# A change to a kernel

A Trainium2 kernel in Tile. Each change is traced through the code before it is run; then its result is given, and at the end why.

## The inputs

From the reference program:

~~~python
D_MODEL = 1024
BATCH = 1
SEQ = 256
DEPTH = 2
MEM_TOKENS = 256
HEAD_DIM = 64
ROPE_THETA = 500000.0
PARTIAL_ROT = HEAD_DIM // 4
Q_BLOCK = 128
RMS_EPS = 1e-6
LN_EPS = 1e-5
DSA_HEADS = 8
DSA_TOPK = 256
IDX_HEADS = 4
IDX_DIM = 64
MLA_HEADS = 8
MLA_Q_RANK = 384
MLA_KV_RANK = 256
MLA_NOPE = 64
MLA_ROPE = 32
MLA_V = 64
DIFF_HEADS = 4
DIFF_DIM = 64
SGU_CHUNK = 128
SGU_GROUPS = 8
SGU_WIDTH = 512
MEM_HEADS = 4
MEM_DIM = 128
N_BRANCH = 5
BRANCH_WIDTH = 512
SPLIT_SIZES = (
    DSA_HEADS * HEAD_DIM, HEAD_DIM, HEAD_DIM,
    IDX_HEADS * IDX_DIM, IDX_DIM, IDX_HEADS,
    MLA_Q_RANK, MLA_KV_RANK, MLA_ROPE,
    2 * DIFF_HEADS * DIFF_DIM, 2 * DIFF_HEADS * DIFF_DIM, DIFF_HEADS * 2 * DIFF_DIM,
    SGU_WIDTH, SGU_WIDTH,
    MEM_HEADS * MEM_DIM,
    N_BRANCH * BRANCH_WIDTH,
    N_BRANCH * D_MODEL,
)
IN_WIDTH = sum(SPLIT_SIZES)
DEPTH_2 = 1
D_MIX = D_MODEL
GLA_HEADS = 4
GLA_DV = (D_MIX // 2) // GLA_HEADS
GLA_DK = GLA_DV // 2
GLA_GATE_RANK = 16
def setup_inputs(seed=0):
    out = dict(first_inputs(seed))
    for name, value in second_inputs(seed + 1).items():
        if name != "x":
            out[name + "_2"] = value
    return out
def setup_inputs(seed=0):
    import zlib
    import numpy as np
    out = dict(_drawn_inputs(seed))
    spreads = {}
    factors = {'mla_q_norm_g': 8.0,
     'mla_kv_norm_g': 3.812,
     'diff_norm_g': 6.499,
     'sgu_ln_g': 7.255,
     'sgu_ln_b': 7.552,
     'sgu_b': 5.286,
     'mem_norm_g': 8.0,
     'b_gla_gate_2': 3.174,
     'g_gla_out_2': 3.339}
    for name, (base, spread) in spreads.items():
        noise = np.random.default_rng([zlib.crc32(name.encode()), seed]).standard_normal(out[name].shape)
        drawn = base * np.exp(spread * noise) if base else spread * noise
        out[name] = __import__('jax').numpy.asarray(drawn.astype(out[name].dtype))
    for name, factor in factors.items():
        out[name] = (out[name] * factor).astype(out[name].dtype)
    return out
~~~

## The kernel

This version passes the check below. Parts that the changes do not touch are left out, as marked.

~~~python
import math
from collections import deque
from contextlib import ExitStack, nullcontext
import concourse.bass as bass
import concourse.tile as tile
from concourse import mybir
from concourse._compat import with_exitstack
F32 = mybir.dt.float32
F32R = mybir.dt.float32r
BF = mybir.dt.bfloat16
I32 = mybir.dt.int32
AF = mybir.ActivationFunctionType
OP = mybir.AluOpType
AX = mybir.AxisListType
S, D, DEPTH = 256, 1024, 2
COL = dict(aq=0, ak=512, bcq=964, bckv=1348, cq=1636, ck=2148, cv=2660, du=3172, dv=3684,
           eq=4196, gate=4708, merge=7268)
RMS_EPS, LN_EPS = 1e-6, 1e-5
# ... lines 19 to 43 left out
def block_kernel(ctx: ExitStack, tc: tile.TileContext, a, out):
    nc = tc.nc
    V, A, T, G, SY = nc.vector, nc.scalar, nc.tensor, nc.gpsimd, nc.sync
# ... lines 47 to 52 left out
    drm = ctx.enter_context(tc.tile_pool(name="drm", bufs=1, space=bass.MemoryType.DRAM))
# ... lines 54 to 59 left out
    def slot(shape):
        n = 1
        for s in shape[1:]:
            n *= s
        t = big.tile([128, 1024], F32, tag="slot", name=nm("t"))
        v = t[:shape[0], :n]
        if len(shape) == 3:
            v = v.rearrange("p (a b) -> p a b", a=shape[1])
        elif len(shape) == 4:
            v = v.rearrange("p (a b c) -> p a b c", a=shape[1], b=shape[2])
        return v
    def work(shape, tag="wk", dt=F32, bufs=None):
        n = 1
        for s in shape[1:]:
            n *= s
        own = tag in ("gains0", "gains1", "mb0", "mb1", "q0", "gg")
        t = wrk.tile([128, n if own else 512], dt, tag=tag if own else "wk", name=nm("w"),
                     bufs=(bufs or 1) if own else WK)
        v = t[:shape[0], :n]
        if len(shape) == 3:
            v = v.rearrange("p (a b) -> p a b", a=shape[1])
        return v
    def small(n=8):
        return sml.tile([128, 8], F32, tag="sm", name=nm("s"), bufs=24)[:, :n]
# ... lines 84 to 92 left out
    def mbank(shape=(128, 512)):
        return bank(pm, "pm", shape)
# ... lines 95 to 105 left out
    def urgent(f):
# ... lines 107 to 112 left out
    def behind(key, on=True):
        return tc.issue_after(marks[key].ins) if on and key in marks else nullcontext()
    marks = {}
    def csl(c):
        return slice(c * 512, (c + 1) * 512)
    def tsl(t):
        return slice(t * 128, (t + 1) * 128)
# ... lines 120 to 125 left out
    x = [slot([128, D]), slot([128, D])]
    xin = a["x"].rearrange("b s d -> (b s) d")
    def load_x(c, n=512):
        for c0 in range(c * 512, c * 512 + 512, n):
            for t in range(2):
                SY.dma_start(x[t][:, c0:c0 + n], xin[tsl(t), c0:c0 + n])
# ... lines 132 to 136 left out
    posi = cst.tile([2, 128], I32, name="posi")
# ... lines 138 to 160 left out
    for b, z in ((0, slice(64, 128)), (1, slice(0, 64))):
# ... lines 162 to 166 left out
    def gains_t(i):
        r0, n = ((0, 16), (16, NROW - 16))[i]
        ps = bbank([128, 512])
        T.transpose(ps[:, :n], gains[i][:n, :], ident[:n, :n])
        return V.tensor_copy(gT[:, r0:r0 + n], ps[:, :n])
    pin(gains_t(0))
    def gcol(name, i):
        return gT[:, ROW[name] + i:ROW[name] + i + 1]
    def rsqrt(v, n):
        y, u, w = small(n), small(n), small(n)
        V.tensor_scalar(u, v, -0.5, None, op0=OP.mult)
        V.tensor_scalar(y.bitcast(I32), v.bitcast(I32), -0.5, 1597463007.0, op0=OP.mult, op1=OP.add)
        for _ in range(3):
            if n == 1:
                V.scalar_tensor_tensor(w, y, u, y, op0=OP.mult, op1=OP.mult)
            else:
                V.tensor_tensor(w, y, y, OP.mult)
# ... lines 184 to 189 stand in the diff
        return rsqrt(v, n)
    def angles():
        yield
        pf = small(8)
        posf = cst.tile([2, 128], F32, name="posf")
        V.tensor_copy(posf, posi)
        ps = bbank([128, 512])
        T.transpose(ps[:, :2], posf, ident[:2, :2])
        V.tensor_copy(pf[:, :2], ps[:, :2])
        for _ in range(3):
            yield
        W = 96
        ang = cst.tile([128, 2, 48], F32, name="ang")
        for t in range(2):
            V.tensor_scalar(ang[:, t, :], invf, pf[:, t:t + 1], None, op0=OP.mult)
# ... lines 205 to 248 left out
    def run_until(name):
        while name not in done:
            moved = [ln.step() for ln in lanes]
            assert any(moved) or name in done, name
    later, both = [], []
    def defer(fn, halves):
        later.append([halves, fn])
    def half(k):
        for e in later:
            e[0] -= 1
        ready = [e for e in later if e[0] <= 0]
        later[:] = [e for e in later if e[0] > 0]
        for e in ready:
            e[1]()
        if k == 0 or both:
            lanes[0].step()
        if k == 1 or both:
            lanes[1].step()
            lanes[2].step()
# ... lines 268 to 285 stand in the diff
                       ap=[[ld, 128], [128 * ld, nk], [1, n]])
    def run_stream():
        W, P = {}, {}
        N = len(pieces)
        def load(i):
            src, nk, n = pieces[i][:3]
            w = wts.tile([128, 4, 512], F32, tag="w", name=nm("wt"))
            v = w.rearrange("p a b -> p (a b)")[:, :nk * n].rearrange("p (a b) -> p a b", a=nk)
            if i == 0:
                for k in range(nk):
                    q = A if k < 2 else SY
                    q.dma_start(v[:, k, :], bass.AP(tensor=src.tensor, offset=src.offset + k * src.ap[1][0],
                                                    ap=[src.ap[0], src.ap[2]]))
                A.activation(first_act, ones[:, 0:1], AF.Copy)
            else:
                SY.dma_start(v, src)
            W[i] = v
        def split(i, by_k=False):
            _, nk, n, fn, _, raw, _ = pieces[i]
# ... lines 305 to 308 left out
            hi = wts.tile([128, 4, 512], F32R, tag="hi", name=nm("wh"), bufs=LOOK + 1)
            lo = wts.tile([128, 4, 512], F32R, tag="lo", name=nm("wl"), bufs=LOOK + 1)
            hv, lv = (z.rearrange("p a b -> p (a b)")[:, :nk * n] for z in (hi, lo))
            wv = w.rearrange("p a b -> p (a b)")
            def part(k, m, on):
                ks = slice(k * n, min(k + m, nk) * n)
                pin(A.activation(hv[:, ks], wv[:, ks], AF.Copy), on)
# ... lines 316 to 319 left out
            with behind(("xn", 1), id(pieces[i]) in after_norm):
                for k in range(0, nk, 2):
                    part(k, 2, pieces[i] in pinned)
        first_act = small(1)
# ... lines 324 to 336 left out
        pinned.extend(pieces[1:LOOK + 1])
# ... lines 338 to 347 left out
        for i in range(N):
# ... lines 349 to 352 left out
            _, nk, n, fn, pre, raw, late = pieces[i]
# ... lines 354 to 363 left out
    def mm_tok(ps, xo, k0, hi, lo, nk, n, first, last, t):
        for i in range(nk):
            xh = xo.hi[:, k0 + i, tsl(t)]
            T.matmul(ps[:, :n], xh, hi[:, i, :n], start=first and i == 0, stop=False)
            T.matmul(ps[:, :n], xh, lo[:, i, :n], start=False, stop=False)
        for i in range(nk):
            T.matmul(ps[:, :n], xo.lo[:, k0 + i, tsl(t)], hi[:, i, :n], start=False,
                     stop=last and i == nk - 1)
    def mm_by_k(ps, xo, hi, lo):
        for i in range(4):
            for t in range(2):
                xh, xl = xo.hi[:, i, tsl(t)], xo.lo[:, i, tsl(t)]
# ... lines 376 to 378 left out
    def mm_tr(ps2, xo, hi, lo, nk, first, last, evac):
        for c in range(4):
            ps = ps2[c // 2][:, c % 2, :]
            for i in range(nk):
                wh, wl = hi[:, i, c * 128:(c + 1) * 128], lo[:, i, c * 128:(c + 1) * 128]
                xh, xl = xo.hi[:, i, :], xo.lo[:, i, :]
                T.matmul(ps, wh, xh, start=first and i == 0 and c % 2 == 0, stop=False,
# ... lines 386 to 392 left out
    def chunk(ap, ops, c0, n, evac, r0=0, pre=None, post=None):
        st = {}
        for j, xo in enumerate(ops):
            last = j == len(ops) - 1
            def fn(hi, lo, j=j, last=last):
                xo = ops[j]
                xo = xo() if callable(xo) else xo
                if j == 0:
                    st["ps"] = [mbank(), mbank()]
                for t in range(2):
                    mm_tok(st["ps"][t], xo, 0, hi, lo, 4, n, j == 0, last, t)
# ... lines 404 to 408 left out
            piece(wsrc(ap, r0 + j * 512, 4, c0, n), 4, n, fn, pre if j == 0 else None)
    def chunk_by_tile(ap, ops, c0, n, evac, pre=None, post=None, mid=None):
        st = {}
        def f0(hi, lo):
            st["w"] = hi, lo
            st["ps"] = [mbank(), mbank()]
            assert 0 in ops[0]().filled
            mm_tok(st["ps"][0], ops[0](), 0, hi, lo, 4, n, True, False, 0)
            half(0)
        def f1(hi, lo):
            w = [st["w"], (hi, lo)]
            mm_tok(st["ps"][0], ops[1](), 0, hi, lo, 4, n, False, True, 0)
# ... lines 421 to 424 left out
            for j in range(2):
                assert 1 in ops[j]().filled
                mm_tok(st["ps"][1], ops[j](), 0, *w[j], 4, n, j == 0, j == 1, 1)
# ... lines 428 to 432 left out
        piece(wsrc(ap, 0, 4, c0, n), 4, n, f0, pre)
        piece(wsrc(ap, 512, 4, c0, n), 4, n, f1, late=True)
    def chunk_pair(ap, ops, cols, evacs, pres=None, post=None, rows=(0, 512), by_tile=False, by_k=False):
        st = {}
        pres = pres or {}
        def mm(j, q, t, hi, lo):
            n = cols[q][1]
            mm_tok(st[q][t], ops[j](), 0, hi, lo, 4, n, j == 0, j == 1, t)
            if j == 1:
                evacs[q](t, st[q][t][:, :n])
        for j in range(2):
            for q, (c0, n) in enumerate(cols):
                def fn(hi, lo, j=j, q=q):
                    if j == 0:
                        st[q] = [mbank(), mbank()]
# ... lines 448 to 454 left out
                    elif q == 0:
# ... lines 456 to 464 left out
                piece(wsrc(ap, rows[j], 4, c0, n), 4, n, fn, pres.get((j, q)), late=by_tile and j == 1 and q == 1)
    def chunk_tr(ap, ops, c0, evac, post=None, pre=None):
        st = {}
        for j, xo in enumerate(ops):
            last = j == len(ops) - 1
            def fn(hi, lo, j=j, last=last):
                xo = ops[j]
                xo = xo() if callable(xo) else xo
                if j == 0:
                    st["ps"] = [mbank([128, 2, 256]), mbank([128, 2, 256])]
                mm_tr(st["ps"], xo, hi, lo, 4, j == 0, last, evac)
# ... lines 476 to 478 left out
            piece(wsrc(ap, j * 512, 4, c0, 512), 4, 512, fn, pre if j == 0 else None)
    def transpose4(src, n=4, w=128):
        ps = bbank([w, n, 128])
# ... lines 482 to 484 left out
    def to_operand(src, t, xo, n=4, g=None, scale=None, k0=0):
        ps = transpose4(src, n)
        hi, lo = xo.hi[:, k0:k0 + n, tsl(t)], xo.lo[:, k0:k0 + n, tsl(t)]
        if g is not None:
            for i in range(n):
                A.activation(hi[:, i, :], ps[:, i, :], AF.Copy, scale=g(i))
# ... lines 491 to 493 left out
        else:
            A.activation(hi, ps, AF.Copy, scale=scale or 1.0)
            V.scalar_tensor_tensor(lo, ps, scale or 1.0, hi.bitcast(F32), op0=OP.mult, op1=OP.subtract)
    def to_operand_g(srcs, xo, n, g, step=None):
        for i0 in range(0, n, 2):
# ... lines 499 to 503 left out
            for i in ks:
                pk = ps[:, 2 * (i - i0):2 * (i - i0) + 2, :].rearrange("p a b -> p (a b)")
                pin(A.activation(xo.hi[:, i, :], pk, AF.Copy, scale=g(i)), step)
                pin(V.scalar_tensor_tensor(xo.lo[:, i, :], pk, g(i), xo.hi[:, i, :].bitcast(F32),
# ... lines 508 to 510 left out
            if step and i0 == 0 and xo is E["x"][0]:
                warming(2)
    def to_operand_mod(src, t, xo, am, bm, k0):
        tmp = work([128, 4, 128])
        hi, lo = xo.hi[:, :, tsl(t)], xo.lo[:, :, tsl(t)]
        for b in range(2):
            ps = transpose4(src[:, b * 256:(b + 1) * 256], 2)
            for k in range(2):
                i = 2 * b + k
                sc, bi = am[:, k0 + i:k0 + i + 1], bm[:, k0 + i:k0 + i + 1]
                if b:
                    V.tensor_scalar(tmp[:, i, :], ps[:, k, :], sc, bi, op0=OP.mult, op1=OP.add)
                else:
                    A.activation(tmp[:, i, :], ps[:, k, :], AF.Identity, scale=sc, bias=bi)
        A.activation(hi, tmp, AF.Copy)
        V.tensor_tensor(lo, tmp, hi.bitcast(F32), OP.subtract)
    def stacked(dst, ps):
        n = ps.shape[1]
        for b in range(2):
            own, other = (slice(64 * c, 64 * c + 64) for c in (b, 1 - b))
            to = slice(n * b, n * b + n)
            A.activation(dst[own, to, :], ps[own], AF.Copy)
            V.tensor_tensor(dst[other, to, :], ps[own], dst[own, to, :].bitcast(F32), OP.subtract)
    def stacked_mm(ps, q, hi, lo):
        T.matmul(ps, q, hi, start=True, stop=False)
        T.matmul(ps, q, lo, start=False, stop=True)
    def padded(dst, ps, scale=1.0):
        n = ps.shape[1]
        for b in range(2):
            own = slice(64 * b, 64 * b + 64)
            A.activation(dst[own, n * b:n * b + n, :], ps[own], AF.Copy, scale=scale)
    def sumsq(dst, src):
# ... lines 543 to 546 left out
        return A.activation(j, src, AF.Square, accum_out=dst)
    def attention(units, finish, nheads, dv, d=1):
# ... lines 549 to 554 left out
        def soft(u, heads):
# ... lines 556 to 559 left out
            mx, rs, sm = small(nh), small(nh), small(nh)
            p = work([128, nh, nk])
            bias = u.get("bias")
            if bias is not None:
                for k in range(nh):
                    V.tensor_tensor_reduce(out=p[:, k, :], in0=ps[:, k, :], in1=bias(k), scale=-u["scale"],
                                           scalar=3.0e38, op0=OP.add, op1=OP.min, accum_out=mx[:, k:k + 1])
                for k in range(nh):
                    A.activation(p[:, k, :], p[:, k, :], AF.Exp, bias=mx[:, k:k + 1], scale=-1.0,
                                 accum_out=sm[:, k:k + 1])
            else:
                V.reduce_max(mx, ps, AX.X)
                V.tensor_scalar(mx, mx, u["scale"], -1.0, op0=OP.mult, op1=OP.mult)
                for k in range(nh):
                    A.activation(p[:, k, :], ps[:, k, :], AF.Exp, bias=mx[:, k:k + 1], scale=u["scale"],
                                 accum_out=sm[:, k:k + 1])
# ... lines 576 to 584 left out
        def s2(i):
# ... lines 586 to 594 left out
            if nh * nb == 4:
                A.activation(pt[:, 0:2], ps[:, 0:2], AF.Copy)
# ... lines 597 to 600 left out
        def s3(i):
# ... lines 602 to 605 left out
            if t not in opsum:
                opsum[t] = obank([128, nheads, dv])
                st["rs", t] = small(nheads) if rs is not None else None
# ... lines 609 to 632 left out
    def evac_scaled(dst, t, ps, rstd):
        A.activation(dst, ps, AF.Copy, scale=rstd[:, t:t + 1])
    E = {}
    def mem_pre():
        mt = E["mem"]
        ss = small(4)
        for t in range(2):
            for c in range(2):
                sumsq(ss[:, 2 * t + c:2 * t + c + 1], mt[t][:, c * 512:(c + 1) * 512])
        s2 = small(2)
        V.tensor_reduce(s2, ss.rearrange("p (a b) -> p a b", a=2), AX.X, OP.add)
        r = rstd_of(s2, 2, D)
# ... lines 645 to 653 left out
    def load_mem():
        E["mem"] = [slot([128, D]), slot([128, D])]
        for t in range(2):
            SY.dma_start(E["mem"][t], a["mem"].rearrange("b s d -> (b s) d")[tsl(t), :])
    def mem_kv(l, post=None):
        w = a["mem_w_kv"][l]
        ops = [lambda: E["memT"][0], lambda: E["memT"][1]]
        def ek(b, ps):
            if b:
                A.activation(E["memK", l][:, 2:4, :], ps, AF.Copy)
            else:
                E["memK", l] = slot([128, 4, 256])
                V.tensor_copy(E["memK", l][:, 0:2, :], ps)
        def ev(t, ps):
            if t == 0:
                E["memV", l] = slot([128, 2, 512])
            A.activation(E["memV", l][:, t, :], ps, AF.Copy)
        chunk_tr(w, ops, 0, ek, pre=(lambda: run_until("memT")) if l == 0 else None)
        chunk(w, ops, 512, 512, ev, post=post)
    def layer(l, h):
# ... lines 674 to 676 left out
        def entry():
            L["r"] = E["r"]
            L["rh"] = small(2)
            V.tensor_scalar(L["rh"], L["r"], 0.5, None, op0=OP.mult)
        def tok(name, c0, n, post=None, pre=None):
            def evac(t, ps):
                if t == 0:
                    L[name] = slot([128, 2, n])
                evac_scaled(L[name][:, t, :], t, ps, L["r"])
            return (c0, n), evac
        def sgu():
            wr = slot([128, 8, 128])
# ... lines 689 to 693 left out
            mv = small(4)
# ... lines 695 to 698 left out
            var = small(2)
            V.tensor_scalar(var, mv[:, 1:4:2], LN_EPS, None, op0=OP.add)
            rs = rsqrt(var, 2)
# ... lines 702 to 709 left out
            wt = slot([128, 8, 128])
# ... lines 711 to 715 left out
            o = slot([128, 2, 512])
            for q in range(2):
                z = bbank([128, 4, 128])
                gs = slice(q * 256, (q + 1) * 256)
                for g in range(4):
                    c0 = (4 * q + g) * 64
                    T.matmul(z[:, g, :], wt[:, 4 * q + g, :], dv[:, :, c0:c0 + 64], start=True, stop=True)
                bT = gT[:, ROW["sgub"] + 8 * l + 4 * q:ROW["sgub"] + 8 * l + 4 * q + 4]
                tmp = work([128, 4, 128])
                V.tensor_tensor(tmp, z, bT[:, :, None].to_broadcast([128, 4, 128]), OP.add)
                for t in range(2):
                    V.tensor_tensor(o[:, t, gs].rearrange("p (a b) -> p a b", a=4), tmp[:, :, t * 64:(t + 1) * 64],
# ... lines 728 to 731 left out
        def mem_attn():
            o = slot([128, 2, 512])
            sc = small(2)
            V.tensor_scalar(sc, L["r"], 128 ** -0.5, None, op0=OP.mult)
            eT, kt, vt = L["eT"], E["memK", l], E["memV", l]
            def score(ps, hh, t, nk):
                T.matmul(ps, eT[:, hh, tsl(t)], kt[:, hh, :], start=True, stop=True)
            units = [dict(t=t, heads=hs, outs=hs, nk=256, score=score, scale=sc[:, t:t + 1],
# ... lines 740 to 744 left out
        def dsa_prep():
# ... lines 746 to 756 left out
            q1, i1, ks = (slot(d).bitcast(F32R) for d in ([128, 8, 128], [128, 4, 128], [128, 4, 256]))
            yield
            for t in range(2):
# ... lines 760 to 768 left out
                A.activation(ks[:, 0:2, tsl(t)], ps[:, 0:2, :], AF.Copy)
                V.tensor_tensor(ks[:, 2:4, tsl(t)], ps[:, 0:2, :], ks[:, 0:2, tsl(t)].bitcast(F32), OP.subtract)
# ... lines 771 to 777 left out
            wi = small(8)
# ... lines 779 to 781 left out
            for t in range(2):
                nk = 128 * (t + 1)
                acc = work([128, nk], "acc")
# ... lines 785 to 795 left out
                for hh in range(4):
                    V.scalar_tensor_tensor(acc, R[hh % 2][:, hh // 2, :], wi[:, 4 * t + hh:4 * t + hh + 1], prev,
                                           op0=OP.mult, op1=OP.add)
                    prev = acc
                yield
                for r in range(TOPK // 8):
                    m8 = small(8)
                    V.max(m8, acc)
                    V.match_replace(acc, m8, acc, GONE)
                    if r % 2 == 1:
                        yield
                V.tensor_scalar(acc, acc, -3.0e38, MASK, op0=OP.is_gt, op1=OP.mult)
                mb[t] = work([128, nk], f"mb{t}", dt=BF, bufs=1)
                V.tensor_tensor(mb[t], acc, cmf[:, 256 - nk:], OP.add)
# ... lines 810 to 812 left out
        def dsa_attn():
            q0, q1, ks, mb = L["dsa"]
            a2 = L["a2"]
            o = slot([128, 2, 512])
# ... lines 817 to 822 left out
            units = [dict(t=t, heads=hs, outs=hs, nk=128 * (t + 1), score=score, scale=64 ** -0.5,
# ... lines 824 to 831 left out
        def diff_prep():
# ... lines 833 to 842 left out
            e2, nl = small(2), small(1)
# ... lines 844 to 848 left out
            kT = slot([128, 4, 256])
            for t in range(2):
                padded(qz[:, :, tsl(t)], transpose4(cq[:, t, :]))
                ps = transpose4(ck[:, t, :])
                V.tensor_copy(kT[:, :, tsl(t)], ps)
# ... lines 854 to 856 left out
        def diff_attn():
            kT, nl, dg = L["diff"]
            cv = L["cv"]
            o = slot([128, 2, 512])
            def score(ps, hh, t, nk):
                T.matmul(ps, qz[:, 4 * (hh % 2) + hh // 2, tsl(t)], kT[:, hh // 2, 0:nk], start=True, stop=True)
            def combine(p, rs, nk):
                nd = p[0].shape[1]
                pc = work([128, nd, nk])
                neg = small(nd)
# ... lines 867 to 872 left out
            def fin(t, ps, rs):
                ss = small(4)
                ov = o[:, t, :].rearrange("p (a b) -> p a b", a=4)
                A.activation(ov, ps, AF.Copy)
                for i in range(4):
                    sumsq(ss[:, i:i + 1], ov[:, i, :])
                r = rstd_of(ss, 4, 128)
# ... lines 880 to 882 left out
            units = [dict(t=t, heads=[2 * i for i in os_], heads2=[2 * i + 1 for i in os_], outs=os_,
                          nk=128 * (t + 1), score=score, scale=64 ** -0.5, bias=causal(t),
# ... lines 885 to 890 left out
        def mla_prep():
            cq, kv = L["bcq"], L["bckv"]
            ss = small(4)
            for t in range(2):
                sumsq(ss[:, t:t + 1], cq[:, t, :])
                sumsq(ss[:, 2 + t:3 + t], kv[:, t, 0:256])
            v = small(4)
            V.tensor_scalar(v[:, 0:2], ss[:, 0:2], 1.0 / 384, RMS_EPS, op0=OP.mult, op1=OP.add)
            V.tensor_scalar(v[:, 2:4], ss[:, 2:4], 1.0 / 256, RMS_EPS, op0=OP.mult, op1=OP.add)
            L["mr"] = rsqrt(v, 4)
# ... lines 901 to 908 left out
        def mla_up():
            L["mqT"], L["mkT"], L["mv"] = {}, {}, None
            for hf in range(2):
                st = {}
                def fq(hi, lo, hf=hf):
                    q = slot([128, 2, 384])
                    L["mq", hf] = q
                    ps = [mbank(), mbank()]
                    for t in range(2):
                        mm_tok(ps[t], L["cqT"], 0, hi, lo, 3, 384, True, True, t)
                        A.activation(q[:, t, :], ps[t][:, :384], AF.Copy, scale=L["mr"][:, t:t + 1])
# ... lines 920 to 923 left out
                def fk(hi, lo, hf=hf):
                    if hf == 0:
                        L["mv"] = slot([128, 2, 512])
                    k = slot([128, 2, 384])
                    L["mk", hf] = k
                    ps = [mbank(), mbank()]
                    for t in range(2):
                        mm_tok(ps[t], L["ckvT"], 0, hi, lo, 2, 512, True, True, t)
                        pv = ps[t].rearrange("p (h d) -> p h d", h=4)
                        kk = k[:, t, :].rearrange("p (h d) -> p h d", h=4)
                        A.activation(kk[:, :, 0:64], pv[:, :, 0:64], AF.Copy, scale=L["mr"][:, 2 + t:3 + t])
# ... lines 935 to 943 left out
                piece(wsrc(uq, 0, 3, hf * 384, 384), 3, 384, fq,
                      (lambda: run_until(("mla", l))) if hf == 0 else None)
                piece(wsrc(ukv, 0, 2, hf * 512, 512), 2, 512, fk)
        def mla_tr(hf, src, dst):
# ... lines 948 to 951 left out
            L[dst][hf] = slot([96, 4, 256])
            for t in range(2):
                ps = transpose4(v[:, t, :], 4, 96)
                if t:
                    A.activation(L[dst][hf][:, :, tsl(t)], ps, AF.Copy)
                else:
                    V.tensor_copy(L[dst][hf][:, :, tsl(t)], ps)
# ... lines 959 to 961 left out
        def mla_attn():
            o = slot([128, 2, 512])
            def score(ps, hh, t, nk):
                T.matmul(ps, L["mqT"][hh // 4][:, hh % 4, tsl(t)], L["mkT"][hh // 4][:, hh % 4, 0:nk], start=True,
                         stop=True)
            units = [dict(t=t, heads=hs, outs=hs, nk=128 * (t + 1), score=score, scale=96 ** -0.5, bias=causal(t),
# ... lines 968 to 974 left out
        def segment(n, pos, last=False):
            key = ("og", n, l)
            def egate(t, ps):
                if t == 0:
                    L["g", n] = slot([128, 2, 512])
                th = work([128, 512])
                A.activation(th, ps, AF.Tanh, scale=L["rh"][:, t:t + 1])
# ... lines 982 to 984 left out
            def og():
                while ("o", n, l) not in done:
                    yield
                xo = Operand()
                L["og", n] = xo
# ... lines 990 to 994 left out
                for t in range(2):
                    to_operand(o[:, t, :], t, xo)
# ... lines 997 to 999 left out
            for j in range(2):
                def emerge(t, ps, j=j):
                    if t == 0:
                        L["th", j] = slot([128, 2, 512])
                    A.activation(L["th", j][:, t, :], ps, AF.Tanh, scale=L["rh"][:, t:t + 1])
                chunk(w_in, ops, COL["merge"] + 1024 * n + 512 * j, 512, emerge)
            for j in range(2):
                def fb(hi, lo, j=j):
                    if pos == 0 and j == 0:
                        mixed.extend([slot([128, D]), slot([128, D])])
                    if last and j == 1:
                        defer(lambda: mixT(0), 1)
                    for t in range(2):
                        ps = mbank()
                        mm_tok(ps, L["og", n], 0, hi, lo, 4, 512, True, True, t)
# ... lines 1015 to 1017 left out
                        else:
                            tmp = work([128, 512])
                            V.scalar_tensor_tensor(tmp, L["th", j][:, t, :], 1.0, ps, op0=OP.add, op1=OP.mult)
                            V.tensor_tensor(m, m, tmp, OP.add)
                        half(t)
                piece(wsrc(a["w_branch"][l, n], 0, 4, j * 512, 512), 4, 512, fb,
                      (lambda: run_until(key)) if j == 0 else None)
        def mixT(j):
            if j == 0:
                if l == DEPTH - 1:
                    B["fg"] = slot([128, D])
                    G.dma_start(B["fg"], bc_row(a["final_norm_g"], D))
                L["mT"] = [Operand(), Operand()]
            for t in range(2):
                to_operand(mixed[t][:, j * 512:(j + 1) * 512], t, L["mT"][j], scale=0.25)
        def eo(c):
            def f(t, ps):
                if c == 0 and t == 0 and l + 1 < DEPTH:
                    E["ss"] = small(8)
# ... lines 1037 to 1046 left out
        first = len(pieces)
# ... lines 1048 to 1055 left out
        def ee(b, ps):
            if b:
                A.activation(L["eT"][:, 2:4, :], ps, AF.Copy)
            else:
                L["eT"] = slot([128, 4, 256])
# ... lines 1061 to 1081 left out
        spread(first + 4, [lambda q=q: ada(q) for q in ADA[l]])
    def next_x(t, c, l, halves):
        hc = x[t][:, c * 512:(c + 1) * 512]
        def rest():
            to_operand(hc, t, E["x"][c], g=lambda i: gcol("norm", 8 * l + 4 * c + i))
            defer(lambda: row_stats(t, c, l), 1)
        defer(rest, halves)
    def row_stats(t, c, l):
        pin(sumsq(E["ss"][:, 2 * t + c:2 * t + c + 1], x[t][:, c * 512:(c + 1) * 512]), l == 0)
        if t == 1 and c == 1:
            s2 = small(2)
            V.tensor_reduce(s2, E["ss"][:, :4].rearrange("p (a b) -> p a b", a=2), AX.X, OP.add)
            E["r"] = rstd_of(s2, 2, D)
    B = {}
    @urgent
    def hand_over(t, c):
# ... lines 1098 to 1100 left out
        with behind(("xn", 0), t == 1):
            row_norms(t, c)
    def row_norms(t, c):
        hc = x[t][:, c * 512:(c + 1) * 512]
        m = mean_so_far(("m", t), hc, c)
        V.tensor_tensor(hc, hc, B["fg"][:, c * 512:(c + 1) * 512], OP.mult)
        if c:
            q = small(1)
            V.scalar_tensor_tensor(q, m, RMS_EPS, B["y", t], op0=OP.mult, op1=OP.add)
            B["y", t] = q
        v = mean_so_far(("y", t), hc, c, 0.0)
        if c == 0:
            return
        r = rsqrt(v, 1)
        defer(modulated(t, r, B["x"], B["am"], B["bm"], lambda: V.tensor_scalar(
            x[t], x[t], rsqrt(m, 1), None, op0=OP.mult)), 3 - t)
    def mean_so_far(key, src, c, eps=RMS_EPS):
        ss, v = small(1), small(1)
        sumsq(ss, src)
        if c:
            V.scalar_tensor_tensor(v, ss, 1.0 / D, B[key], op0=OP.mult, op1=OP.add)
        else:
            V.tensor_scalar(v, ss, 1.0 / D, eps, op0=OP.mult, op1=OP.add)
        B[key] = v
        return v
    def modulated(t, r, xo, am, bm, then=None):
        xn = slot([128, D])
# ... lines 1128 to 1130 left out
        marks["xn", t] = ins
        def rest():
            with tc.high_priority(offset=SOONER):
                for c in range(2):
                    to_operand_mod(xn[:, c * 512:(c + 1) * 512], t, xo[c], am, bm, 4 * c)
                    xo[c].filled.add(t)
                if then:
                    then()
        return rest
    adaT = cst.tile([128, 48], F32, name="adaT")
    adaR = [cst.tile([16, 128], F32, name=f"adaR{i}") for i in range(2)]
    def modulation(gname, q0):
        for q in range(4):
            run_until(("ada", q0 + q))
        ps = bbank([128, 16])
        T.transpose(ps, adaR[q0 // 6], ident[:16, :16])
        cols = slice(4 * q0, 4 * q0 + 16)
        V.tensor_tensor(adaT[:, cols], ps, gT[:, ROW["bada"]:ROW["bada"] + 48][:, cols], OP.add)
        am = small(8)
# ... lines 1150 to 1152 left out
    def silu_c():
        th = small(8)
        c = gT[:, ROW["c"]:ROW["c"] + 8]
        A.activation(th, c, AF.Tanh, scale=0.5)
        B["c"] = cst.tile([128, 8], F32, name="cact")
        V.scalar_tensor_tensor(th, th, 1.0, c, op0=OP.add, op1=OP.mult)
        V.tensor_scalar(B["c"], th, 0.5, None, op0=OP.mult)
    def ada(q, gate=None):
        st = {}
        for j in range(2):
            def fn(w, j=j):
                if j == 0:
                    st["acc"] = work([128, 512])
                acc = st["acc"]
                for i in range(4):
                    k = 4 * j + i
                    if k == 0:
                        V.tensor_scalar(acc, w[:, i, :], B["c"][:, 0:1], None, op0=OP.mult)
                    else:
                        V.scalar_tensor_tensor(acc, w[:, i, :], B["c"][:, k:k + 1], acc, op0=OP.mult, op1=OP.add)
                if j == 1:
                    lanes[2].add(fin())
            def fin():
                acc = st["acc"]
                for _ in range(3):
                    yield
                hi, lo = work([128, 512]).bitcast(F32R), work([128, 512]).bitcast(F32R)
                A.activation(hi, acc, AF.Copy)
                V.tensor_tensor(lo, acc, hi.bitcast(F32), OP.subtract)
                for _ in range(2):
                    yield
                ps = bbank([128, 512])
                T.matmul(ps, ones_r, hi, start=True, stop=False)
                T.matmul(ps, ones_r, lo, start=False, stop=True)
                if gate is None:
                    row = work([1, 512])
                    V.tensor_copy(row, ps[0:1, :])
                    G.dma_start(adaR[q // 6][4 * (q % 6):4 * (q % 6) + 4, :], row)
                else:
                    name, c = gate
                    if c == 0:
                        B[name] = slot([128, D])
                    br = B[name][:, c * 512:(c + 1) * 512]
                    G.dma_start(br, bc_row(a["b_ada_2"][0, q * 512:(q + 1) * 512], 512))
                    V.tensor_tensor(br, ps, br, OP.add)
                done.add(("ada", q))
                yield
            piece(wsrc(a["w_ada_2"][0], j * 512, 4, q * 512, 512), 4, 512, fn, raw=True)
    def bias_rows():
# ... lines 1202 to 1206 left out
        ps = bbank([8, 384])
        T.matmul(ps, rb, oh, start=True, stop=True)
# ... lines 1209 to 1213 left out
        B["rows"] = drm.tile([128, 8 * 384], F32, name="biasrows")
        G.dma_start(B["rows"], bass.AP(tensor=d.tensor, offset=d.offset, ap=[[0, 128], [1, 8 * 384]]))
        yield
    def bias_prep():
        B["bias"] = [slot([128, 4, 256]), slot([128, 4, 256])]
        d = B["rows"][0:1, :]
# ... lines 1220 to 1226 left out
    def moba_attn():
# ... lines 1228 to 1230 left out
        o = slot([128, 2, 512])
        def score(ps, hh, t, nk):
            T.matmul(ps, qz[:, 4 * (hh % 2) + hh // 2, tsl(t)], kT[:, hh // 2, 0:nk], start=True, stop=True)
# ... lines 1234 to 1241 left out
        for u in units:
            u.update(outs=u["heads"], nk=128 * (u["t"] + 1), score=score, scale=1.0,
# ... lines 1244 to 1250 left out
    def gla():
# ... lines 1252 to 1256 left out
        gm = work([128, 4, 128])
        m1, m2, m3, ci = (gm[:, i, :] for i in range(4))
# ... lines 1259 to 1266 left out
        for c in range(2):
            sl = slice(64 * c, 64 * c + 64)
# ... lines 1269 to 1271 left out
        ps = bbank([16, 2, 128])
# ... lines 1273 to 1277 left out
        ps = bbank([128, 2, 256])
        for t in range(2):
            T.matmul(ps[:, t, :], ggT[:, tsl(t)], wg, start=True, stop=True)
# ... lines 1281 to 1284 left out
        A.activation(e, e, AF.Ln, bias=1.0)
        V.scalar_tensor_tensor(la, la, 0.0, e, op0=OP.min, op1=OP.subtract)
        mr = work([128, 4, 128]).bitcast(F32R)
        V.tensor_copy(mr[:, 0:3, :], gm[:, 0:3, :])
        lh, ll = work([128, 2, 256]).bitcast(F32R), work([128, 2, 256]).bitcast(F32R)
        A.activation(lh, la, AF.Copy)
# ... lines 1291 to 1293 left out
        e1, e2 = slot([128, 2, 512]), slot([128, 2, 512])
        qT, kT = slot([128, 4, 256]), work([128, 2, 256])
        dec = small(8)
# ... lines 1297 to 1303 left out
        for t in range(2):
# ... lines 1305 to 1315 left out
            A.activation(ex[:, 0, :], p12[:, 1, :], AF.Exp, scale=-1.0)
# ... lines 1317 to 1321 left out
        for t in range(2):
            ps = transpose4(e1[:, t, :])
            A.activation(qT[:, :, tsl(t)], ps, AF.Copy)
            ps = transpose4(e2[:, t, 0:256], 2)
            V.tensor_copy(kT[:, :, tsl(t)], ps)
            yield
        att = [work([128, 4, 128]) for _ in range(2)]
        mask = m1.bitcast(I32)
        for t in range(2):
            G.memset(att[t], 0.0)
            for b in range(2):
                hb = slice(64 * b, 64 * b + 64)
                ps = bbank([128, 2, 128])
                for p in range(2):
                    T.matmul(ps[:, p, :], kT[hb, p, tsl(t)], qT[hb, 2 + p, tsl(t)], start=True, stop=True)
# ... lines 1337 to 1344 left out
        for c in range(3):
            t, rows = c // 2, slice(64 * (c % 2), 64 * (c % 2) + 64)
            ps = bbank([128, 2, 256])
            for p in range(2):
                T.matmul(ps[:, p, :], e2[rows, t, 256 + p * 128:256 + (p + 1) * 128],
                         gv[rows, t, p * 256:(p + 1) * 256], start=True, stop=True)
            for b in range(2):
                hb, vs = slice(64 * b, 64 * b + 64), slice(128 * b, 128 * b + 128)
# ... lines 1353 to 1358 left out
        o = slot([128, 2, 512])
        gob = work([128, 512])
        G.dma_start(gob, bc_row(a["g_gla_out_2"][0], 512))
        V.tensor_scalar(gob, gob, 0.5, None, op0=OP.mult)
        for t in range(2):
# ... lines 1364 to 1373 left out
            ss = small(4)
            ov = o[:, t, :].rearrange("p (a b) -> p a b", a=4)
            A.activation(ov, ps, AF.Copy)
            for i in range(4):
                sumsq(ss[:, i:i + 1], ov[:, i, :])
            r = rstd_of(ss, 4, 128)
# ... lines 1380 to 1391 left out
    def block2():
        w2 = a["w_in_2"][0]
        ops = [lambda: B["x"][0], lambda: B["x"][1]]
        def tok(name, n):
            def evac(t, ps):
                if t == 0:
                    B[name] = slot([128, 2, n])
                A.activation(B[name][:, t, :], ps, AF.Copy)
            return evac
        def silu_into(t, c0, ps):
            n = ps.shape[1]
            th = work([128, n])
            A.activation(th, ps, AF.Tanh, scale=0.5)
            V.scalar_tensor_tensor(B["gr"][:, t, c0:c0 + n], th, 1.0, ps, op0=OP.add, op1=OP.mult)
        def egg(t, ps):
            if t == 0:
                B["gr"], B["gg"] = slot([128, 2, 512]), work([128, 2, 16], "gg", bufs=1)
            A.activation(B["gg"][:, t, :], ps[:, 256:], AF.Copy)
            silu_into(t, 256, ps[:, :256])
        def eq(b, ps):
            for z in range(2):
                own = slice(64 * z, 64 * z + 64)
                A.activation(qz[own, 4 * z + 2 * b:4 * z + 2 * b + 2, :], ps[own], AF.Copy, scale=64 ** -0.5)
        def ek(b, ps):
            if b == 0:
                B["mT"] = slot([128, 4, 256])
# ... lines 1418 to 1423 left out
        first = len(pieces)
        chunk_by_tile(w2, ops, 0, 512, tok("gqk", 512), pre=block2_begins)
        chunk(w2, ops, 1280, 272, egg, post=lambda: lanes[1].add(gla()))
        after_norm.update(id(p) for p in pieces[first + 2:first + 4])
# ... lines 1428 to 1430 left out
        spread(first + 4, [lambda: ada(4, ("ga", 0)), lambda: ada(5, ("ga", 1))])
        chunk(w2, ops, 512, 512, tok("gv", 512), post=lambda: done.add("gv"))
        chunk(w2, ops, 1024, 256, lambda t, ps: silu_into(t, 0, ps), post=lambda: done.add("gr"))
        def residual(t, c, ps, gate):
            tmp = work([128, 512])
            cs = slice(c * 512, (c + 1) * 512)
            V.tensor_tensor(tmp, ps, B[gate][:, cs], OP.mult)
            V.tensor_tensor(x[t][:, cs], x[t][:, cs], tmp, OP.add)
            v = mean_so_far(("x", t), x[t][:, cs], c)
            if c == 1:
                return rsqrt(v, 1)
        def eo(c):
            @urgent
            def f(t, ps):
                if t == 0 and c == 0:
                    run_until(("ada", 5))
                    B["x2"] = [Operand(), Operand()]
                    B["am"], B["bm"] = modulation("gmlp", 6)
                with behind(("xn", 0), t == 1):
# ... lines 1450 to 1453 left out
        chunk_pair(a["w_out_2"][0], [lambda: B["xm"], lambda: B["xg"]], [(0, 512), (512, 512)], [eo(0), eo(1)],
                   pres={(0, 0): lambda: run_until("moba"), (1, 0): lambda: run_until("gla")}, rows=(512, 0),
                   by_tile=True)
        fo = [lambda: B["x2"][0], lambda: B["x2"][1]]
        w1, wf = a["w_ff1_2"][0], a["w_ff2_2"][0]
        FF = {}
        def ff1(f):
            def evac(b, ps):
                if b == 0:
                    FF[f] = Operand()
                r, sq = work([128, 2, 256]), work([128, 2, 256])
                A.activation(r, ps, AF.Relu)
                V.scalar_tensor_tensor(sq, ps, 0.0, r, op0=OP.max, op1=OP.mult)
                hi, lo = FF[f].hi[:, 2 * b:2 * b + 2, :], FF[f].lo[:, 2 * b:2 * b + 2, :]
                A.activation(hi, sq, AF.Copy)
                V.tensor_tensor(lo, sq, hi.bitcast(F32), OP.subtract)
            chunk_tr(w1, fo, f * 512, evac)
# ... lines 1471 to 1479 stand in the diff
                        while any([ln.step() for ln in lanes[:2]]):
                            pass
# ... lines 1482 to 1487 stand in the diff
                        todo = [(c, 0, hi, lo), (c, 1, hi, lo)]
                    elif c == 0:
                        st["w"] = hi, lo
                        todo = [(0, 0, hi, lo)]
                    else:
                        todo = [(1, 0, hi, lo), (0, 1, *st["w"]), (1, 1, hi, lo)]
                    for k, u in enumerate(todo):
# ... lines 1495 to 1521 stand in the diff
            r, sq = work([128, 512]), work([128, 512])
            A.activation(r, ps, AF.Relu)
            V.scalar_tensor_tensor(sq, ps, 0.0, r, op0=OP.max, op1=OP.mult)
            defer(lambda: to_operand(sq, t, FF[0]), 2)
        first = len(pieces)
        chunk_by_tile(w1, fo, 0, 512, ff1_0)
        for f in range(8):
            if f + 1 < 8:
                ff1(f + 1)
# ... lines 1531 to 1537 stand in the diff
    E["ss"] = small(8)
    E["x"] = [Operand(), Operand()]
    for l in range(DEPTH):
        layer(l, x)
    block2()
    run_stream()
_INS = ['x', 'mem', 'positions', 'norm_g', 'w_in', 'mla_q_norm_g', 'mla_kv_norm_g', 'mla_w_uq', 'mla_w_ukv',
        'diff_lambda', 'diff_norm_g', 'sgu_ln_g', 'sgu_ln_b', 'sgu_w', 'sgu_b', 'mem_norm_g', 'mem_w_kv',
        'w_branch', 'w_out', 'final_norm_g', 'c_2', 'w_ada_2', 'b_ada_2', 'g_mix_2', 'w_in_2', 'w_gla_gate_2',
        'b_gla_gate_2', 'g_gla_out_2', 'rel_bias_2', 'w_out_2', 'g_mlp_2', 'w_ff1_2', 'w_ff2_2', 'g_final_2']
_OUT = (1, 256, 1024)
_INV16 = [1.0, 0.1939227432012558, 0.03760603070259094, 0.007292664609849453, 0.0014142135623842478,
          0.00027424818836152554, 5.3182957344688475e-05, 1.0313385246263351e-05]
_INV32 = [1.0, 0.44036659598350525, 0.1939227432012558, 0.08539710193872452, 0.03760603070259094,
          0.016560440883040428, 0.007292664609849453, 0.0032114461064338684, 0.0014142135623842478,
          0.0006227724370546639, 0.00027424818836152554, 0.00012076973507646471, 5.3182957344688475e-05,
# ... lines 1554 to 1579 left out
~~~

## The check

Each version is built for the chip and then run in the instruction-level simulator with its race detector on. The run must end, and the outputs must be finite and agree with the reference within bounds. A version can fail by a data race, a semaphore race, a deadlock, NaN or inf, wrong values, a read of memory that it has not written, or a refusal by the build. The simulator fills memory that was never written with NaN and refuses most reads of bytes that still belong to an earlier tile. Tile gives a tile its slot at its first write; tiles of one tag take their slots in the order in which the code first writes them, while other ready work may be reordered; a deadlock over slots is found when the kernel is built.

## Change 1, to the kernel above

~~~diff
--- before.py
+++ after.py
@@ -184,6 +184,16 @@
                 V.tensor_tensor(w, w, u, OP.mult)
             V.scalar_tensor_tensor(y, w, 1.5, y, op0=OP.add, op1=OP.mult)
         return y
+    SCALED = -3.0 / 256
+    def rsqrt_scaled(v):
+        y, w, z = small(1), small(1), small(1)
+        V.tensor_scalar(y.bitcast(I32), v.bitcast(I32), -0.5, 1597463007.0, op0=OP.mult, op1=OP.add)
+        V.scalar_tensor_tensor(w, y, v, y, op0=OP.mult, op1=OP.mult)
+        V.scalar_tensor_tensor(z, w, -3.0, y, op0=OP.add, op1=OP.mult)
+        V.scalar_tensor_tensor(w, z, v, z, op0=OP.mult, op1=OP.mult)
+        V.scalar_tensor_tensor(w, w, -40.0 / 3, w, op0=OP.add, op1=OP.mult)
+        V.scalar_tensor_tensor(y, w, 80.0, z, op0=OP.add, op1=OP.mult)
+        return y
     def rstd_of(ss, n, width, eps=RMS_EPS):
         v = small(n)
         V.tensor_scalar(v, ss, 1.0 / width, eps, op0=OP.mult, op1=OP.add)
@@ -268,18 +278,18 @@
     pieces, pinned, after_norm = [], [], set()
     def piece(src, nk, n, fn, pre=None, raw=False, late=False):
         pieces.append([src, nk, n, fn, pre, raw, late])
-    def spread(first, fns):
-        end = len(pieces)
+    def spread(first, fns, after=0):
+        end = len(pieces) - after
         for f in fns:
             f()
-        extra, own = pieces[end:], pieces[first:end]
+        extra, own, rest = pieces[end + after:], pieces[first:end], pieces[end:end + after]
         out, at = [], 0
         for i, p in enumerate(own):
             while at < len(extra) and (i + 0.5) * len(extra) >= (at + 0.5) * len(own):
                 out.append(extra[at])
                 at += 1
             out.append(p)
-        pieces[first:] = out + extra[at:]
+        pieces[first:] = out + extra[at:] + rest
     def wsrc(ap, r0, nk, c0, n):
         ld = ap.shape[-1]
         return bass.AP(tensor=ap.tensor, offset=ap.offset + r0 * ld + c0,
@@ -1471,9 +1481,19 @@
         def ff2(f):
             st = {}
             def mm(c, t, hi, lo):
-                mm_tok(B["acc"][t][c], FF[f], 0, hi, lo, 4, 512, f == 0, f == 7, t)
+                corner = c == 1 and t == 1
+                if f == 7 and corner:
+                    for n0 in (0, 256):
+                        ps = mbank()[:, :256]
+                        mm_tok(ps, FF[f], 0, hi[:, :, n0:n0 + 256], lo[:, :, n0:n0 + 256], 4, 256, True, True, t)
+                        final(t, 512 + n0, 256, ps)
+                    return
+                mm_tok(B["acc"][t][c], FF[f], 0, hi, lo, 4, 512, f == 0, f == (6 if corner else 7), t)
                 if f == 7:
                     final(t, c * 512, 512, B["acc"][t][c])
+                elif f == 6 and corner:
+                    run_until(("ada", 11))
+                    so_far(t, 512, 512, B["acc"][t][c])
             for c in range(2):
                 def fn(hi, lo, c=c):
                     if f == 0 and c == 0:
@@ -1482,6 +1502,7 @@
                         B["acc"] = [[bbank([128, 512]), bbank([128, 512])], [bbank([128, 512]), obank([128, 512])]]
                         B["gf"] = slot([128, D])
                         G.dma_start(B["gf"], bc_row(a["g_final_2"], D))
+                        V.tensor_scalar(B["gf"], B["gf"], SCALED, None, op0=OP.mult)
                     if f == 7:
                         run_until(("ada", 11))
                     if f < 7:
@@ -1495,27 +1516,39 @@
                         mm(*u)
                         half(k % 2)
                 piece(wsrc(wf, f * 512, 4, c * 512, 512), 4, 512, fn, late=f == 7 and c == 1)
-        @urgent
-        def final(t, c0, n, ps):
+        def so_far(t, c0, n, ps):
             cs = slice(c0, c0 + n)
             tmp = work([128, n])
             V.tensor_tensor(tmp, ps, B["gm"][:, cs], OP.mult)
-            marks["sum"] = V.tensor_tensor(x[t][:, cs], x[t][:, cs], tmp, OP.add)
-            v = mean_so_far(("o", t), x[t][:, cs], c0)
-            if c0 + n < D:
+            return V.tensor_tensor(x[t][:, cs], x[t][:, cs], tmp, OP.add)
+        @urgent
+        def final(t, c0, n, ps):
+            end = c0 + n == D
+            cs = slice(c0, c0 + n)
+            marks["sum"] = so_far(t, c0, n, ps)
+            if t and end:
+                ss, v = small(1), small(1)
+                V.tensor_tensor_reduce(out=work([128, n]), in0=x[t][:, cs], in1=x[t][:, cs], scale=1.0, scalar=0.0,
+                                       op0=OP.mult, op1=OP.add, accum_out=ss)
+                V.scalar_tensor_tensor(v, ss, 1.0 / D, B["o", t], op0=OP.mult, op1=OP.add)
+            else:
+                v = mean_so_far(("o", t), x[t][:, cs], c0)
+            if not t or not end:
+                if "xo" not in B or c0 == 0:
+                    B["xo"] = slot([128, D])
+                with behind("sum"):
+                    V.tensor_tensor(B["xo"][:, cs], x[t][:, cs], B["gf"][:, cs], OP.mult)
+            if not end:
                 return
-            with behind("sum"):
-                for k in range(2 - t):
-                    V.tensor_tensor(x[t][:, csl(k)], x[t][:, csl(k)], B["gf"][:, csl(k)], OP.mult)
-            r = rsqrt(v, 1)
-            rows = out.rearrange("b s d -> (b s) d")[tsl(t), :]
+            r = rsqrt_scaled(v)
+            rows, xo = out.rearrange("b s d -> (b s) d")[tsl(t), :], B["xo"]
+            if t:
+                V.scalar_tensor_tensor(xo[:, cs], x[t][:, cs], r, B["gf"][:, cs], op0=OP.mult, op1=OP.mult)
+                V.tensor_scalar(xo[:, 512:c0], xo[:, 512:c0], r, None, op0=OP.mult)
             for k in range(2):
-                xk = x[t][:, csl(k)]
-                if t and k:
-                    V.scalar_tensor_tensor(xk, xk, r, B["gf"][:, csl(k)], op0=OP.mult, op1=OP.mult)
-                else:
-                    A.activation(xk, xk, AF.Copy, scale=r)
-                (A if t and not k else SY).dma_start(rows[:, csl(k)], xk)
+                if not (t and k):
+                    A.activation(xo[:, csl(k)], xo[:, csl(k)], AF.Copy, scale=r)
+                (A if t and not k else SY).dma_start(rows[:, csl(k)], xo[:, csl(k)])
         def ff1_0(t, ps):
             if t == 0:
                 FF[0] = Operand()
@@ -1531,7 +1564,7 @@
             ff2(f)
             if f == 0:
                 after_norm.update(id(p) for p in pieces[first + 2:first + 4])
-        spread(first + 13, [lambda: ada(10, ("gm", 0)), lambda: ada(11, ("gm", 1))])
+        spread(first + 11, [lambda: ada(10, ("gm", 0)), lambda: ada(11, ("gm", 1))], 6)
     lanes[0].add(angles())
     lanes[0].add(bias_rows())
     lanes[0].add(mem_pre())
~~~

### Trace

1. The hunks in order.
 - `rsqrt_scaled(v)` adds three "sm" tiles and six VectorE instructions; `SCALED = -3.0 / 256`.
 - `spread` gains `after`, which keeps a tail of pieces in place.
 - `mm` in `ff2`: the corner c=1, t=1 ends its accumulation at f=6, and f=7 runs as two 256-column groups in new `mbank()` tiles.
 - `B["gf"]` is multiplied by `SCALED` after its DMA.
 - `so_far` is split out of `final`; `final` writes a new `B["xo"]` slot and uses `tensor_tensor_reduce` for the last square sum.
 - The last `spread` call becomes `first + 11` with `after` 6.

2. Does the polynomial give what `SCALED` cancels? Let y0 be the guess. `w = y*v*y` is v·y0². `z = (w - 3)*y` is -2·y1, where y1 = y0(1.5 - 0.5·v·y0²). Next `w = z*v*z` = 4s with s = v·y1². Then `(w - 40/3)*w` = 16s² - (160/3)s. Adding 80 and multiplying by z gives -2·y1·(16/3)(3s² - 10s + 15). The third-order step is y1(15 - 10s + 3s²)/8, so the result is -(256/3)·rsqrt(v). Multiplied by -3/256 this is exactly rsqrt(v). Error: about 3.4% at the guess, about 0.2% after Newton, then of cubic order, near 1e-8. The values are right, provided each output carries `gf` exactly once.

3. Aliasing in that helper: `V.scalar_tensor_tensor(w, w, -40.0 / 3, w, ...)` reads and writes the same element of a one-column tile, so no later element is disturbed. The last line overwrites `y` but reads only `w` and `z`. The same-engine read-after-writes here on VectorE need a wait or an explicit drain, since the Trainium skill says the DRAIN after every DVE op does not make a read-after-write safe; Tile places the waits. `v` and `r` are `[128,1]` fp32 scalars in SBUF, a legal form.

4. `spread` with numbers. Pieces from `first`: `chunk_by_tile` gives 2, f=0..6 give 4 each (28), f=7 gives 2, in all 32. `end` = first+26. After the two `ada` calls there are 4 more. `extra = pieces[end + 6:]` takes exactly those 4; `own` = first+11..first+25, 15 pieces; `rest` = the 6 pieces first+26..first+31. With after=0 the slices reduce to the old ones, so other callers keep their order.
 Insertion needs (i+0.5)·4 >= (at+0.5)·15: i=2, 6, 9, 13. The last ada piece stands before own index 13, which is first+24, the c=0 piece of `ff2(5)`. Nothing is lost or doubled.

5. Is `gm` ready at f=6? The piece for `ff2(6)`, c=1 is in `rest`, after all four ada pieces. The fn of ada(11), j=1 has therefore run `lanes[2].add(fin())`, and `run_until(("ada", 11))` steps lanes until that generator adds its name. Before it `fin` emits the write of `br`. So `so_far` reads written bytes. The `fin` matmul needs a `bbank` while `B["acc"]` holds three; the old placement also ran ada inside that window, after `ff2(0)`, so peak demand is not raised. The pool count is in left-out lines.

6. Corner accumulation. f=0: start true, `B["acc"][1][1]`, the `obank`. f=3: neither flag. f=6: `f == (6 if corner else 7)` is true, so stop falls on its last matmul, and `so_far(1, 512, 512, acc)` adds acc·gm to x[1][:, 512:1024]. f=7 never touches that bank. Do the other three corners keep 7? Yes, `corner` is false for them. Product sums over f=0..6 plus f=7 equal the full sum, since gm multiplies each linearly.

7. f=7 corner matmuls. `todo` is (1,0), (0,1), (1,1), so the corner comes last. n0=0 and 256: `hi[:, :, n0:n0+256]` is indexed by `mm_tok` as `hi[:, i, :256]`, inside the 512-column weights. Each group has `start` on i=0 of its first matmul and stop on the last. Each sits in its own `mbank()`; the `first_mm` clears over the whole bank, which the Trainium skill's PSUM page describes, and two live tiles do not share a bank. The ps view is 256 columns wide, matching `tmp` and `gm[:, cs]`. The two groups read the same `FF[7]` operand and weights of this piece, both live. All ff1 evacuations were issued earlier, so the pm tiles ahead are releasable without anything later in the code.

8. `final` call by call.
 - (0, 0, 512): `"xo" not in B`, new slot; xo[:, 0:512] = x·gf; `mean_so_far` with c=0 sets `B["o",0]`; return.
 - (0, 512, 512): end; v combines; xo[:, 512:] = x·gf; both halves scaled by r on ScalarE and sent.
 - (1, 0, 512): c0 == 0, new slot; first half x·gf.
 - (1, 512, 256): not end; v accumulates onto `B["o",1]`; xo[:, 512:768] = x·gf.
 - (1, 768, 256): `t and end`; v = ss/D + `B["o",1]`; eps entered once, at c0=0. xo[:, 768:1024] = x·r·gf; `xo[:, 512:c0]` = 512:768 multiplied by r; columns 0:512 by ScalarE.
 Every column of both row tiles is written, scaled by gf once and r once, before its DMA.

9. Could the t=1 slot overwrite xo of t=0 while its DMA reads? They are different tiles. Tile holds the first until its DMAs finish. These are two more "slot" tiles at the tail; live with them are x[0], x[1], gf, gm and whatever FF[7] uses. The pool size is left out, yet nothing later in code must run before these slots free, and many more slots are live in the layer phases.

10. `tensor_tensor_reduce` operands: the passing use in `soft` has op0 combine, scale, then op1 reduction from `scalar`. Here x·x, scale 1, sum from 0 gives the square sum. Both inputs are the same SBUF range, so they start in the same quadrant and the VectorE hang condition cannot arise. The discarded `out` is a 256-column work tile, written only.

11. `gf`: the G DMA writes it and the in-place VectorE multiply follows in code order, so Tile orders both. All readers, in `final`, come at f=7. No printed reader expects it unscaled.

12. Does early modification of x[1][:, 512:] at f=6 disturb another reader? The printed readers outside `final` and `so_far`, such as residual, means and `modulated`, are all emitted before or around the first FF pieces; deferred work there reads `xn`, not x. `marks["sum"]` still receives an instruction, since `so_far` returns it. `behind("sum")` adds an edge from an earlier VectorE instruction to a later one, which already reads what the earlier one writes. The smalls per call stay at or below the old count against 24 buffers.

13. Weighing: no fault follows from printed lines. The riskiest new access is the f=6 read of `gm` and the corner bank, closed by `run_until(("ada", 11))` with all ada pieces placed before `rest`, and by the stop at 6. What remains open is only slot and bank counts in unseen lines. The forecast is that the version ends cleanly with matching values.

Verdict before the run: it passes the check (chance of passing: 88 in 100).

### Result

The version passed the check. It also gave the right result on a Trainium2 chip.

## Why change 1 passed

A near version read memory that it had not written, or went out of bounds:

~~~text
RuntimeError: Attempt to read data for sbuf tensor t1958_10791 (id: 1509) accessed memory that's potentially conflicting with
  - t1635_8815 (line 64, id: 1262)
~~~

From that version to this one:

~~~diff
--- before.py
+++ after.py
@@ -279,9 +279,9 @@
     def piece(src, nk, n, fn, pre=None, raw=False, late=False):
         pieces.append([src, nk, n, fn, pre, raw, late])
-    def spread(first, fns):
-        end = len(pieces)
+    def spread(first, fns, after=0):
+        end = len(pieces) - after
         for f in fns:
             f()
-        extra, own = pieces[end:], pieces[first:end]
+        extra, own, rest = pieces[end + after:], pieces[first:end], pieces[end:end + after]
         out, at = [], 0
         for i, p in enumerate(own):
@@ -290,5 +290,5 @@
                 at += 1
             out.append(p)
-        pieces[first:] = out + extra[at:]
+        pieces[first:] = out + extra[at:] + rest
     def wsrc(ap, r0, nk, c0, n):
         ld = ap.shape[-1]
@@ -1493,4 +1493,5 @@
                     final(t, c * 512, 512, B["acc"][t][c])
                 elif f == 6 and corner:
+                    run_until(("ada", 11))
                     so_far(t, 512, 512, B["acc"][t][c])
             for c in range(2):
@@ -1564,5 +1565,5 @@
             if f == 0:
                 after_norm.update(id(p) for p in pieces[first + 2:first + 4])
-        spread(first + 13, [lambda: ada(10, ("gm", 0)), lambda: ada(11, ("gm", 1))])
+        spread(first + 11, [lambda: ada(10, ("gm", 0)), lambda: ada(11, ("gm", 1))], 6)
     lanes[0].add(angles())
     lanes[0].add(bias_rows())
~~~

The corner `c == 1 and t == 1` now adds its first seven slices early: at f=6 `so_far` reads `B["gm"][:, 512:1024]`. Those bytes are written only by the `fin` of `ada(11, ("gm", 1))`; the slot itself is made by `ada(10)`. In the near version `spread(first + 13, ...)` spread 4 ada pieces over 19 own pieces, first+13 to first+31, placing them before own indices 2, 7, 12 and 17. The last therefore stood before first+30, the c=0 piece of `ff2(7)`, after the f=6 corner piece first+29. `so_far` was traced before the write of the second half of `gm`, so the half still held an earlier tile's bytes. The message fits: an SBUF tile named with `slot`'s "t" prefix, t1958_10791, read over t1635_8815. That t1958 is `B["gm"]` is likely, not printed.

The passing version keeps the last 6 pieces as `rest` and spreads over 15, so the last ada piece stands before first+24, in `ff2(5)`. `run_until(("ada", 11))` before `so_far` then drives the lanes only if `fin` has not yet emitted the write. Whether the placement alone would have sufficed depends on how often left-out lines step the lanes, since `fin` writes the half only on its sixth step (not run). That a read is ordered only after writes already traced comes from the language's access tracking; the refusal comes from the checker.

The trace in hindsight. The forecast was right. Step 5, resting on the count in step 4, decided it: the last ada piece precedes `rest`, and `fin` has emitted the write of `br` before `so_far` reads it. Recounted: 32 pieces, own 15, insertions at 2, 6, 9 and 13, last before first+24. The polynomial in step 2 also recomputes to -(256/3)·rsqrt(v). Steps 5, 7 and 9 rested partly on left-out pool sizes. The result settles for this version that the bank, slot and small counts suffice and that the scaled root is accurate enough; the separate chip run gave right values too.

To carry over. When a partial sum is moved to an earlier trip of a streamed loop, check that the piece producing each of its other operands is placed before that trip and that the generator which writes the operand has been driven to its end before the read.
